# A change to a kernel

A Trainium2 kernel in raw Bass. Each change is traced through the code before it is run; then its result is given, and at the end why.

## The inputs

From the reference program:

~~~python
D_MODEL = 2048
BATCH = 1
SEQ = 256
DEPTH = 1
MIX_WIDTH = D_MODEL
POOL_WIDTH = MIX_WIDTH // 2
POOL_WINDOWS = (2, 4, 8, 16)
POOL_GROUP = POOL_WIDTH // len(POOL_WINDOWS)
ATTN_WIDTH = MIX_WIDTH - POOL_WIDTH
HEAD_DIM = 128
N_HEADS = ATTN_WIDTH // HEAD_DIM
DILATED_PATTERNS = ((128, 1), (512, 4), (2048, 16))
MAX_WINDOW = max(w for w, _ in DILATED_PATTERNS)
Q_BLOCK = 128
IN_WIDTH = POOL_WIDTH + 3 * ATTN_WIDTH
D_FF = 4 * D_MODEL
NORM_EPS = 1e-6
N_BRANCH = 4
BRANCH_WIDTH = 512
EPS = 1e-6
N_MOD = 6
DA_HEADS = 4
DA_QK_DIM = 64
DA_V_DIM = 128
N_BUCKETS = 32
MAX_DISTANCE = 128
ML_HEADS = 4
ML_DIM = 128
ML_CONV = 4
GLA_HEADS = 4
GLA_DK = 64
GLA_DV = 128
GLA_RANK = 16
GLA_TAU = 16.0
CHUNK = 64
S5_CH = 16
S5_GROUPS = BRANCH_WIDTH // S5_CH
S5_STATE = 64
FFN_HIDDEN = -(-(8 * D_MODEL) // (3 * 256)) * 256
DA_QK_W = DA_HEADS * 2 * DA_QK_DIM
DA_V_W = DA_HEADS * DA_V_DIM
ML_W = ML_HEADS * ML_DIM
GLA_K_W = GLA_HEADS * GLA_DK
GLA_V_W = GLA_HEADS * GLA_DV
def setup_inputs(seed=0):
    out = dict(first_inputs(seed))
    for name, value in second_inputs(seed + 1).items():
        if name != "x":
            out[name + "_2"] = value
    return out
def setup_inputs(seed=0):
    import zlib
    import numpy as np
    out = dict(_drawn_inputs(seed))
    spreads = {}
    factors = {'ada_b_2': 3.315,
     'norm_g_2': 7.569,
     'gla_ba_2': 6.012,
     's5_a_re_2': 64.0,
     's5_a_im_2': 64.0,
     's5_log_dt_2': 64.0,
     's5_b_re_2': 64.0,
     's5_b_im_2': 64.0,
     's5_c_re_2': 64.0,
     's5_c_im_2': 64.0,
     's5_glu_b_2': 64.0,
     'b_gate_2': 36.443,
     'rel_bias_2': 7.784}
    for name, (base, spread) in spreads.items():
        noise = np.random.default_rng([zlib.crc32(name.encode()), seed]).standard_normal(out[name].shape)
        drawn = base * np.exp(spread * noise) if base else spread * noise
        out[name] = __import__('jax').numpy.asarray(drawn.astype(out[name].dtype))
    for name, factor in factors.items():
        out[name] = (out[name] * factor).astype(out[name].dtype)
    return out
~~~

## The kernel

This version passes the check below. Parts that the changes do not touch are left out, as marked.

~~~python
from contextlib import ExitStack
import numpy as np
import concourse.bass as bass
from concourse import mybir
F32 = mybir.dt.float32
F32R = mybir.dt.float32r
ALU = mybir.AluOpType
ACT = mybir.ActivationFunctionType
AX_X = mybir.AxisListType.X
P = 128
S = 256
D = 2048
KT = D // P
TT = S // P
EPS = 1e-6
NEG = -1e30
UK = 2
COLS = 512
FT = COLS // P
RAW = 4
LEAD = 4
UA = KT // UK
UB = FT // UK
D_FF = 4 * D
FFN = 5632
MLP_SUPER = D_FF // COLS
FFN_SUPER = FFN // COLS
R_IN, R_OUT, R_MLP, R_IN2, R_GATE, R_OUT2, R_FFN = 0, 8, 12, 44, 56, 76, 80
# ... lines 29 to 32 left out
R_END_H = H_FFN + 3 * FFN_SUPER
# ... lines 34 to 42 left out
BR_HEADS = 4
# ... lines 44 to 67 left out
G_IN, G_OUT, G_MLP, G_IN2, G_GATE, G_OUT2, G_FFN = 0, 1, 2, 10, 11, 13, 14
ADA_AHEAD = 4
ADA_FIRST = [9 + k * 17 // 15 for k in range(KT)]
ADA_ONE = [j for j in range(24) if j % 3 != 2]
# ... lines 72 to 78 stand in the diff
for _n, _w in (("ident", P), ("dist", CW), ("count", CW), ("causal", P), ("levels", len(GLA_LEVELS) * P),
               ("poolfix", len(POOL_WINDOWS) * POOL_PAD), ("s5c", 32), ("rowsel", BR_HEADS * P)):
    CONST[_n] = (_at, _w)
    _at += _w
# ... lines 83 to 116 left out
    for part, n in enumerate(("s5_b_re_2", "s5_b_im_2")):
# ... lines 118 to 154 left out
SEMS = """const_in gain_turned gain_ready vec_in tokens_in small_in x_turned cs_ready lam_sums lam_exps
bias_rows_ready bias_psum bias_copied bias_in hi_ready lo_ready unit_done drained0 drained1 sq_ready sum_ready
var_ready std_ready normed hop_hi hop_ready tok_sums tok_var tok_guess half_done inv_psum xT_ready gain_rows wide_in mix_read
pool_w_in pooled pool_psum pool_ready a_scores a_masked a_negmax a_exp a_probs a_probsT_psum a_probsT
a_out_psum a_out hid_sq hid_turned hid_hi hid_ready ada_used mod_psum mod_summed mod_ready small_w_in gates_ready d_scores
d_masked d_negmax d_exp d_probs d_probsT_psum d_probsT d_out_psum d_out branch_ready hn_sq hn_sum
hn_var hn_std m_conv m_silu m_absz m_log m_rows m_bc m_BT m_qk m_A m_E m_S m_ST_psum m_ST m_out_psum
# ... lines 162 to 168 stand in the diff
        return ctx.enter_context(nc.sbuf_tensor(name, shape, dt))
    sem = {n: ctx.enter_context(nc.semaphore(n)) for n in SEMS}
    x_in = [ctx.enter_context(nc.semaphore(f"x_in{i}")) for i in range(4)]
    raw_landed = [ctx.enter_context(nc.semaphore(f"raw_landed{i}")) for i in range(RAW)]
    ada_landed = [ctx.enter_context(nc.semaphore(f"ada_landed{i}")) for i in range(ADA_RING)]
    drained = [sem["drained0"], sem["drained1"]]
# ... lines 175 to 179 left out
    hid_hi = sb("hid_hi_part", [P, 2, FT, S], F32R)
    hid_lo = sb("hid_lo_part", [P, 2, FT, S], F32R)
# ... lines 182 to 189 left out
    mod = sb("mod", [P, 6 * KT])
    mod_sum = sb("mod_sum", [P, ADA_F])
    gains = sb("gains", [P, P])
    gain5, gain6, gain7, gain8 = (gains[:, i * KT:(i + 1) * KT] for i in range(1, 5))
    gain_rows = arena[:, 71, 0:P]
    sums = sb("token_sums", [P, 6, TT, 4])
    tok_var, tok_guess, tok_inv = (sb(n, [P, 6 * TT]) for n in ("tok_var", "tok_guess", "tok_inv"))
# ... lines 197 to 215 left out
    PS = [ctx.enter_context(nc.psum_tensor(f"ps{i}", [P, 512], F32)) for i in range(8)]
    SETS = [(PS[0], PS[1]), (PS[2], PS[3])]
# ... lines 218 to 223 left out
    def T(t, n=None):
        return arena[:, t, :] if n is None else arena[:, t:t + n, :]
# ... lines 226 to 247 left out
    def span(t, off, n):
        return arena[:, :, :].rearrange("p a b -> p (a b)")[:, t * S + off:t * S + off + n]
    x_tok = flat(x[:, :, :]).rearrange("p (t d) -> p t d", t=TT)
    def tok(t, n):
        return span(t, 0, TT * n).rearrange("p (t d) -> p t d", t=TT)
    def part(c):
        return slice(c * COLS, (c + 1) * COLS)
    HID_TOK, SILU_TOK, PROD_TOK = tok(0, COLS), tok(16, COLS), tok(20, COLS)
    Y_TOK, SCALED_TOK = tok(32, D), tok(0, D)
    MIX_TOK, ACC_TOK, LAST_TOK = tok(0, D), tok(0, D), tok(32, D)
    wide = span(48, 0, D)
    XT = 16
# ... lines 260 to 262 left out
    STAGGER = LEAD
    MIX_COL, NEXT_COL = (8, 1), (0, 9)
    SUM_X, SUM_MLP, SUM_MID, SUM_Y, SUM_MIX, SUM_FFN = range(6)
    def inverse(i, t):
        return tok_inv[:, TT * i + t:TT * i + t + 1]
# ... lines 268 to 278 left out
    TURNED = {3: 0, 5: 4, 7: 14}
# ... lines 280 to 283 left out
    def _(sp):
# ... lines 285 to 290 left out
        def load(R, j, src, cond=True):
            if cond:
                sp.wait_ge(sem["lo_ready"], R * 8 + (j - RAW + 1))
            sp.dma_start(w_raw[:, j % RAW], src).then_inc(raw_landed[j % RAW], 16)
        def load_gate_rows(g):
            sp.wait_ge(sem["gate_bias"], g + 1)
            row = a["b_gate_2"][0][g // 4:g // 4 + 1, part(g % 4)]
            for at in (0, 32):
                sp.dma_start(gate_raw[at:at + 1, :], row).then_inc(sem["gate_rows_in"], 16)
# ... lines 300 to 361 left out
                    sp.wait_ge(sem["lo_ready"], (R_IN2 + 3) * 8 + q - RAW + 1)
# ... lines 363 to 396 left out
        R = R_FFN + 2 + 3 * (FFN_SUPER - 3)
        for j in range(6 * UA):
            ada(ADA_LAST, j, G_FFN, ada_cols(G_FFN))
            c, q = FFN_SUPER - 3 + j // (3 * UA), j % (3 * UA)
# ... lines 401 to 403 left out
            else:
                n, k = (q - 2 * UA) // UB, q % UB
                load(R, j, w_ffn_out[UB * c + k, :, :, n * COLS:(n + 1) * COLS])
# ... lines 407 to 415 stand in the diff
    def _(pe):
        def mm(o, w, r, start=True, stop=True):
            return nc.tensor.matmul(o, w, r, start=start, stop=stop, skip_group_check=True)
        def unit(R, j, s, hi, lo, k0, first, last, ftiles=FT):
            pe.wait_ge(sem["lo_ready"], R * 8 + (j + 1))
            slot = j % LEAD
            for f in range(ftiles):
                o = SETS[s][f // 2][:, (f % 2) * S:(f % 2 + 1) * S]
# ... lines 424 to 428 left out
            m.then_inc(sem["unit_done"], 1)
        def early_unit(j, s, last):
# ... lines 431 to 439 left out
            pe.wait_ge(sem["lo_ready"], R_IN * 8 + (j + 1))
# ... lines 441 to 444 left out
            m.then_inc(sem["unit_done"], 1)
        def token_unit(R, j, s, hi, lo, k0, first, last):
            pe.wait_ge(sem["lo_ready"], R * 8 + (j + 1))
# ... lines 448 to 454 left out
            m.then_inc(sem["unit_done"], 1)
        def token_half(j, s, t, hi, lo, k0, first, last):
            slot, o, rows = j % LEAD, SETS[s][t][:], slice(t * P, (t + 1) * P)
            for k in range(UK):
                mm(o, hi[:, k0 + k, rows], w_hi[:, slot, k, :], start=first and k == 0, stop=False)
                mm(o, hi[:, k0 + k, rows], w_lo[:, slot, k, :], start=False, stop=False)
                m = mm(o, lo[:, k0 + k, rows], w_hi[:, slot, k, :], start=False, stop=last and k == UK - 1)
            return m
        def chunk(R, j0, H, s, hi=hop_hi, lo=hop_lo, nu=UA, ftiles=FT, ready=None, between=None):
# ... lines 464 to 470 left out
        def token_chunk(R, j0, H, s, hi=hop_hi, lo=hop_lo, nu=UA, ready=None, between=None):
            pe.wait_ge(drained[s], H + 1)
            for q in range(nu):
                if ready:
                    ready(q)
                token_unit(R, j0 + q, s, hi, lo, UK * q, q == 0, q == nu - 1)
                if between:
                    between(j0 + q)
# ... lines 479 to 492 left out
            m.then_inc(sem["x_turned"], 1)
        def turn_hidden(src, m, sig, count):
            pe.wait_ge(sig, count)
            pe.wait_ge(sem["hid_ready"], m)
# ... lines 497 to 514 left out
        def modulation(used, spare=4):
            pe.wait_ge(sem["ada_used"], used)
            for f in range(ADA_F):
                m = nc.tensor.transpose(PS[(7, spare)[f // 3]][:, (f % 3) * P:(f % 3 + 1) * P], span(ADA_ACC, f * P, P), ident)
            m.then_inc(sem["mod_psum"], 1)
# ... lines 520 to 533 left out
                pe.wait_ge(sem["inverse_ready"], 1)
# ... lines 535 to 562 left out
                        pe.wait_ge(sem["mod_ready"], G_IN + 1)
# ... lines 564 to 600 left out
                        pe.wait_ge(sem["xT_ready"], TURNED[3] + c)
# ... lines 602 to 611 left out
        def down(R, j0, H, s0, par, ready, between=None):
            pe.wait_ge(sem["hid_ready"], ready)
            for n in range(4):
                s = (s0 + n) % 2
                token_chunk(R, j0 + UB * n, H + (s0 + n) // 2, s, hid_hi[:, par], hid_lo[:, par], UB, between=between)
# ... lines 617 to 619 left out
                pe.wait_ge(sem["xT_ready"], TURNED[3] + 3)
# ... lines 621 to 627 left out
        token_chunk(R_MLP, 0, H_MLP, 0, ready=last_rows)
        with pe.Fori(0, MLP_SUPER // 2 - 1) as i:
            R, H = R_MLP + 1 + 4 * i, H_MLP + 5 * i
# ... lines 631 to 637 left out
        R, H = R_MLP + 29, H_MLP + 35
        token_chunk(R, 0, H, 1, between=turn_at(3, MLP_SUPER - 2))
        down(R, 8, H + 1, 0, 0, MLP_SUPER - 1, between=turn_at(11, MLP_SUPER - 1))
        def turn_half(n, t, src):
            pe.wait_ge(sem["rows_ready"], ROW_SETS[n] + t + 1)
            for b in range(STAGGER):
                if t == 1:
                    pe.wait_ge(sem["xT_ready"], TURNED[n] + b + 1)
                for k in range(2 * b, 2 * b + 2):
                    m = nc.tensor.transpose(PS[4 + b][:, (k % 2) * P:(k % 2 + 1) * P],
                                            src[:, t, k * P:(k + 1) * P], ident)
                m.then_inc(sem["x_turned"], 1)
        def turn_rest(n, c, src):
            pe.wait_ge(sem["rows_ready"], ROW_SETS[n] + c + 1)
            pe.wait_ge(sem["xT_ready"], TURNED[n] + STAGGER + 2 * (c - 1))
            turn_chunk(n, c, src, ((4, 5), (6, 7))[c % 2])
        def staggered_chunk(n, R, H, src, between=None):
            pe.wait_ge(drained[0], H + 1)
            for t in range(TT):
                for q in range(STAGGER):
                    if t == 0:
                        pe.wait_ge(sem["lo_ready"], R * 8 + (q + 1))
# ... lines 660 to 663 left out
                    pe.wait_ge(sem["hop_ready"], HOP[n] + STAGGER * t + q + 1)
                    m = token_half(q, 0, t, hop_hi, hop_lo, UK * q, q == 0, False)
                    if t == 1:
                        m.then_inc(sem["unit_done"], 1)
            for q in range(STAGGER, UA):
                pe.wait_ge(sem["hop_ready"], HOP[n] + UK * (q + 1))
                token_unit(R, q, 0, hop_hi, hop_lo, UK * q, False, q == UA - 1)
        def last_group(u):
            if u == 17:
                modulation((G_MLP + MLP_SUPER // 2) * KT)
# ... lines 674 to 694 stand in the diff
            if u == 12:
                pe.wait_ge(sem["gain_ready"], 1)
                pe.wait_ge(sem["xT_ready"], TURNED[5] + 10)
                turn_gain(4)
        staggered_chunk(5, R_IN2, H_IN2, SCALED_TOK)
        for c in range(1, 4):
            chunk(R_IN2, UA * c, H_IN2 + c // 2, c % 2, ftiles=1 if c == 3 else FT, between=gain_steps)
        modulation((G_IN2 + 1) * KT, 6)
        def attention_steps(h):
            def steps(u):
# ... lines 705 to 721 left out
                if q == 5:
                    if h == 0:
                        pe.wait_ge(sem["mod_ready"], G_IN2 + 1)
# ... lines 725 to 875 left out
                pe.wait_ge(sem["merged_kept"], n)
# ... lines 877 to 881 left out
            m.then_inc(sem["merged_turned"], 1)
        for i in range(4):
            R, H = R_GATE + 5 * i, H_GATE + 4 * i
            steps = (gla_steps, s5_steps, lambda u: s5_steps(40 + u), last_steps)[i]
            for n in range(4):
                g = 4 * i + n
                pe.wait_ge(drained[0], H + n + 1)
                pe.wait_ge(sem["gate_bias"], g + 2)
# ... lines 890 to 894 left out
                if n == 0:
                    pe.wait_ge(sem["hid_ready"], i + (MLP_SUPER + 1))
# ... lines 897 to 910 left out
        for q in range(UA - STAGGER, UA):
            pe.wait_ge(sem["lo_ready"], R_OUT2 * 8 + (3 * UA + q + 1))
            m = token_half(3 * UA + q, 1, 0, hop_hi, hop_lo, UK * q, False, q == UA - 1)
        m.then_inc(sem["half_done"], 1)
        for q in range(UA - STAGGER, UA):
            m = token_half(3 * UA + q, 1, 1, hop_hi, hop_lo, UK * q, False, q == UA - 1)
            m.then_inc(sem["unit_done"], 1)
        pe.wait_ge(sem["mod_ready"], G_FFN)
        turn_half(7, 0, Y_TOK)
        base = MLP_SUPER + 4
        staggered_chunk(7, R_FFN, H_FFN, Y_TOK)
        token_chunk(R_FFN, UA, H_FFN, 1)
        def product_turn(at, m, H):
            def steps(u):
                if u == at:
                    turn_hidden(PROD_TOK, m + base, drained[1], H + 2)
            return steps
        def ffn_step(R, H, at, par, m, between=None):
            token_chunk(R, at, H, 0, between=product_turn(at + 3, m, H - 1))
            token_chunk(R, at + UA, H, 1)
            down(R, at + 16, H + 1, 0, par, m + (base + 1), between=between)
        PAIRS = FFN_SUPER // 2 - 1
        with pe.Fori(0, PAIRS) as i:
            for par in range(2):
# ... lines 935 to 952 stand in the diff
            return nc.scalar.activation(o, i, ACT.Copy, scale=scale)
        def split(R, j, first=False, cols=COLS):
            act.wait_ge(raw_landed[j % RAW], (R * (8 // RAW) + j // RAW) * 16 + 16)
            if not first:
                act.wait_ge(sem["unit_done"], R * 8 + (j - LEAD + 1))
            copy(w_hi[:, j % LEAD, :, 0:cols], w_raw[:, j % RAW, :, 0:cols]).then_inc(sem["hi_ready"], 1)
# ... lines 959 to 968 left out
        def squares(n, g, src):
            nc.scalar.activation(T(NORM_SQ[n] + 4 * g, 4), T(src + 4 * g, 4), ACT.Square).then_inc(sem["sq_ready"], 1)
        def token_square(i, c, src, spare):
            for t in range(TT):
                m = nc.scalar.activation(span(spare, t * COLS, COLS), src[:, t, part(c)], ACT.Square, accum_out=sums[:, i, t, c:c + 1])
            return m
        def token_guess(k, i, n=1):
            act.wait_ge(sem["tok_var"], k)
            cols = slice(TT * i, TT * (i + n))
            inverse_root(tok_guess[:, cols], tok_var[:, cols]).then_inc(sem["tok_guess"], 1)
        def evict_turned(n, c, banks, scale, bias=None):
            act.wait_ge(sem["x_turned"], TURNED[n] + c + 1)
# ... lines 981 to 987 left out
            m.then_inc(sem["xT_ready"], 1)
        chained = [0]
        def then(ins):
            chained[0] += 1
            ins.then_inc(sem["act_chain"], 1)
            act.wait_ge(sem["act_chain"], chained[0])
        def inverse_root(o, v):
            return nc.scalar.activation(o, v, ACT.Abs_reciprocal_sqrt)
# ... lines 996 to 1001 left out
            act.wait_ge(sem["xT_ready"], TURNED[n] + b // 2 + 1)
# ... lines 1003 to 1007 left out
        act.wait_ge(sem["cleared"], 1)
# ... lines 1009 to 1019 left out
        def first_mixer(u):
# ... lines 1021 to 1027 left out
                    m.then_inc(sem["tok_sums"], 1)
# ... lines 1029 to 1044 left out
            for h in range(HEADS):
                if u == SCORES_AT[h] + 1:
                    act.wait_ge(sem["a_negmax"], h + 1)
                    e = span(46, CW * (h % 2), CW)
                    for qt, cols in enumerate((slice(0, P), slice(P, CW))):
                        m = nc.scalar.activation(e[:, cols], e[:, cols], ACT.Exp, scale=A_SCALE,
                                                 bias=st[:, h % 2, 2 + qt:3 + qt])
# ... lines 1052 to 1060 left out
            for i, first in enumerate((0, 2)):
                if u == (57, 59)[i]:
                    for g, bank in zip(POOL_ORDER[first:first + 2], ((4, 5), (6, 7))[i]):
                        act.wait_ge(sem["pool_psum"], POOL_ORDER.index(g) + 1)
                        for f in range(2):
                            m = nc.scalar.activation(T(2 * g + f), PS[bank][:, f * S:(f + 1) * S], ACT.Copy,
                                                     scale=vec("pool_scale", 2 * g + f))
# ... lines 1068 to 1098 left out
                act.wait_ge(sem["unit_done"], R_OUT * 8 + 3 * UA + b + 1)
                hi_pair(3, b)
        def hidden_relu(s, H, m):
# ... lines 1102 to 1107 left out
            nc.scalar.activation(T(0, FT), T(0, FT), ACT.Square).then_inc(sem["hid_sq"], 1)
        def hidden_hi(par, m):
# ... lines 1110 to 1112 left out
            i.then_inc(sem["hid_hi"], 1)
        for j in range(UA):
            split(R_MLP, j + LEAD)
            if j == 0:
                act.wait_ge(drained[1], H_MLP + 1)
                token_square(SUM_MLP, 3, x_tok, 40).then_inc(sem["tok_sums"], 1)
# ... lines 1119 to 1124 left out
        act.wait_ge(sem["inverse_ready"], 2)
# ... lines 1126 to 1133 left out
                if j == 23:
                    hidden_relu(0, H_MLP + 5 * i + 3, 2 * i + 2)
        def both_squares(c):
            act.wait_ge(drained[c % 2], H_IN2 - 2 + c // 2 + 2)
# ... lines 1138 to 1151 stand in the diff
            act.wait_ge(sem["tok_var"], k)
            cols = slice(TT * SUM_MID + t, TT * SUM_Y + t + 1, TT)
            inverse_root(tok_guess[:, cols], tok_var[:, cols]).then_inc(sem["tok_guess"], 1)
        def hi_half(n, t, b):
            cols = slice(t * P, (t + 1) * P)
            act.wait_ge(sem["xT_ready"], TURNED[n] + STAGGER * t + b + 1)
            copy(hop_hi[:, 2 * b:2 * b + 2, cols], T(XT + 2 * b, 2)[:, :, cols]).then_inc(sem["hop_hi"], 1)
        def rest_rows(n, c, gain, shift):
            act.wait_ge(sem["x_turned"], TURNED[n] + 2 * STAGGER + c - 1)
# ... lines 1161 to 1164 left out
            m.then_inc(sem["xT_ready"], 1)
            act.wait_ge(sem["xT_ready"], TURNED[n] + 2 * STAGGER + c - 1)
            for b in (2 * c, 2 * c + 1):
                copy(hop_hi[:, 2 * b:2 * b + 2], T(XT + 2 * b, 2)).then_inc(sem["hop_hi"], 2)
        for j in range(3 * UA - LEAD):
            split(R_MLP + 29, j + LEAD)
            if j in (4, 12):
                hidden_hi(0 if j == 4 else 1, MLP_SUPER - (2 if j == 4 else 1))
            if j == 7:
# ... lines 1174 to 1196 stand in the diff
                act.wait_ge(sem["small_w_in"], 16 * 2 * (q + RAW))
        def projection_unit(c, q):
            ahead = (UA * c + q + LEAD) // UA
            if ahead == 3:
                narrow_wait(ahead, (q + LEAD) % UA)
            split(R_IN2, UA * c + q + LEAD, cols=P if ahead == 3 else COLS)
# ... lines 1203 to 1222 left out
        for h in range(BR_HEADS):
            c = 4 + h
            for q in range(UA):
                projection_unit(c, q)
                if q in (1, 2):
# ... lines 1228 to 1230 left out
                    for qt, cols in enumerate((slice(0, P), slice(P, CW))):
                        i = nc.scalar.activation(e[:, cols], e[:, cols], ACT.Exp, bias=st[:, 0, 2 * m + qt:2 * m + qt + 1],
                                                 accum_out=st[:, 1, 2 * m + qt:2 * m + qt + 1])
# ... lines 1234 to 1252 left out
        def gate_bias_hi(g):
            act.wait_ge(sem["gate_rows_in"], 32 * (g + 1))
            copy(gate_hi[ROWS, g % 2, :], gate_raw[ROWS, :]).then_inc(sem["gate_bias_hi"], 1)
# ... lines 1256 to 1309 left out
                act.wait_ge(sem["hid_ready"], MLP_SUPER + 1)
# ... lines 1311 to 1336 left out
        def last_steps(u):
# ... lines 1338 to 1340 left out
            if u == 3:
                act.wait_ge(sem["s_glu_psum"], 1)
                for f in range(4):
                    m = nc.scalar.activation(T(28 + f), PS[4 + f // 2][:, (f % 2) * S:(f % 2 + 1) * S], ACT.Sigmoid,
                                             bias=vec("s5_glu_b_2", f))
# ... lines 1346 to 1362 left out
                            act.wait_ge(sem["hid_ready"], MLP_SUPER + 2)
# ... lines 1364 to 1374 left out
                    act.wait_ge(sem["merged_turned"], n + 1)
                    act.wait_ge(sem["hid_ready"], MLP_SUPER + 4)
                    for b in range(2):
                        m = copy(T(16 + FT * n + 2 * b, 2), halves(PS[5 + b][:]))
                    m.then_inc(sem["merged_kept"], 1)
                if i == 3 and j in (37, 38):
                    for n in ((0, 1), (2,))[j - 37]:
                        act.wait_ge(sem["merged_kept"], n + 1)
# ... lines 1383 to 1387 left out
        def row_guess(k, col, n=1):
            act.wait_ge(sem["tok_var"], k)
            inverse_root(tok_guess[:, col:col + n], tok_var[:, col:col + n]).then_inc(sem["tok_guess"], 1)
# ... lines 1391 to 1393 left out
                act.wait_ge(sem["merged_turned"], 4)
# ... lines 1395 to 1403 left out
        act.wait_ge(sem["half_done"], 3)
# ... lines 1405 to 1409 left out
            act.wait_ge(sem["res_ready"], h + 1)
            m = row_square(0, h, 59 + 4 * h)
        m.then_inc(sem["tok_sums"], 1)
        act.wait_ge(sem["unit_done"], R_FFN * 8)
# ... lines 1414 to 1419 left out
        for h in range(2):
            act.wait_ge(sem["res_ready"], 3 + h)
            m = row_square(1, h, 24 + 4 * h)
        m.then_inc(sem["tok_sums"], 1)
# ... lines 1424 to 1447 left out
        R, m = R_FFN + 2 + 6 * PAIRS, 2 * PAIRS + MLP_SUPER
        for j in range(48):
            split(R, j + LEAD)
            if j % 24 == 4:
                hidden_hi(j // 24, m + j // 24)
            if j % 24 == 7:
# ... lines 1454 to 1469 stand in the diff
        steps = [0]
        def then(ins):
            steps[0] += 1
            ins.then_inc(sem["dve_chain"], 1)
            dve.wait_ge(sem["dve_chain"], steps[0])
        def stt(o, i0, scalar, i1, op0, op1, **k):
            return V.scalar_tensor_tensor(o, i0, scalar, i1, op0, op1, **k)
        def split(R, j, cols=COLS):
            dve.wait_ge(sem["hi_ready"], R * 8 + (j + 1))
            V.tensor_tensor(w_lo[:, j % LEAD, :, 0:cols], w_raw[:, j % RAW, :, 0:cols],
                            w_hi[:, j % LEAD, :, 0:cols].bitcast(F32), ALU.subtract).then_inc(sem["lo_ready"], 1)
        def halves(ap):
            return ap.rearrange("p (a b) -> p a b", a=2)
        def add_tokens(R, j, s, at, c):
            dve.wait_ge(sem["unit_done"], R * 8 + (j + 1))
# ... lines 1485 to 1491 left out
        def token_variance(k, i, sig, count):
            dve.wait_ge(sig, count)
            v = tok_var[:, TT * i:TT * (i + 1)]
            then(V.reduce_sum(v, sums[:, i], axis=AX_X))
            V.tensor_scalar(v, v, 1.0 / D, EPS, ALU.mult, ALU.add).then_inc(sem["tok_var"], 1)
        def token_inverse(k, i, n=1):
            cols = slice(TT * i, TT * (i + n))
            dve.wait_ge(sem["tok_guess"], k)
            then(newton(tok_inv[:, cols], tok_var[:, cols], tok_guess[:, cols]))
        def norm(n, src, gain, midway=None):
# ... lines 1502 to 1525 left out
        V.memset(bias_all[:], 1.0).then_inc(sem["dve_chain"], 1)
        steps[0] += 1
        dve.wait_ge(sem["dve_chain"], 1)
        dve.sem_inc(drained[0], 1)
        dve.sem_inc(drained[1], 1)
        dve.sem_inc(sem["cleared"], 1)
# ... lines 1532 to 1567 left out
        def modulation(g, spare=4):
            dve.wait_ge(sem["mod_psum"], g + 1)
            for b in range(2):
                m = V.reduce_sum(mod_sum[:, 3 * b:3 * b + 3], PS[(7, spare)[b]][:, 0:3 * P].rearrange("p (f n) -> p f n", f=3),
                                 axis=AX_X)
            m.then_inc(sem["mod_summed"], 1)
            dve.wait_ge(sem["mod_summed"], g + 1)
            vg, r, _ = VEC["ada_b_2"]
            cols = bass.ds(g * ADA_F, ADA_F)
            V.tensor_tensor(mod[:, cols], mod_sum[:], vecs[:, bass.ds(g * ADA_F + (vg * P + r), ADA_F)],
                            ALU.add).then_inc(sem["mod_ready"], 1)
        def first_mixer(u):
            for h in range(HEADS):
# ... lines 1581 to 1592 left out
                if u == SCORES_AT[h] + 2:
                    dve.wait_ge(sem["a_exp"], h + 1)
                    for qt, cols in enumerate(QT):
                        m = stt(s[:, cols], s[:, cols], 1.0, C("count")[:, cols], ALU.mult, ALU.mult,
                                accum_out=stat[:, 4 + qt:5 + qt])
# ... lines 1598 to 1603 left out
            dve.wait_ge(sem["unit_done"], R_IN * 8 + UA * (p + 1))
# ... lines 1605 to 1643 left out
        def s5_outputs():
            wide = [P, 16, S5_CH]
# ... lines 1646 to 1676 left out
                token_variance(1, SUM_X, sem["tok_sums"], 1)
# ... lines 1678 to 1682 left out
                m.then_inc(sem["inverse_ready"], 1)
# ... lines 1684 to 1713 left out
        def hidden_lo(par, m):
            dve.wait_ge(sem["hid_hi"], m + 1)
# ... lines 1716 to 1718 left out
            i.then_inc(sem["hid_ready"], 1)
        def down_ends(R, j, j0, s0, at):
            q = j - j0
            if 0 <= q < 4 * UB and q % UB == UB - 1:
                n = q // UB
                add_tokens(R, j, (s0 + n) % 2, at, n)
        for j in range(UA):
# ... lines 1726 to 1729 left out
            if j == 4:
                token_variance(2, SUM_MLP, sem["tok_sums"], 2)
            if j == 5:
                token_inverse(2, SUM_MLP)
                dve.sem_inc(sem["inverse_ready"], 1)
        with dve.Fori(0, MLP_SUPER // 2 - 1) as i:
            R, H = R_MLP + 1 + 4 * i, H_MLP + 5 * i
            for j in range(4 * UA):
# ... lines 1738 to 1741 left out
                down_ends(R, j, 24, 1, x_tok)
                ada(ADA_ONE, j, i + G_MLP)
                if j == 28:
                    modulation(i + G_MLP)
        dve.wait_ge(sem["mod_ready"], G_MLP + MLP_SUPER // 2 - 1)
        then(stt(gain5, mod[:, KT:2 * KT], 1.0, vec("norm_g_2", 0, KT), ALU.add, ALU.mult))
        V.tensor_tensor(gain6, mod[:, 2 * KT:3 * KT], vec("norm_g_2", KT, KT), ALU.mult).then_inc(sem["gain_ready"], 1)
        dve.wait_ge(sem["gain_ready"], 1)
# ... lines 1750 to 1755 stand in the diff
            m.then_inc(sem["xT_ready"], 1)
        def lo_half(n, t, b):
            cols = slice(t * P, (t + 1) * P)
            dve.wait_ge(sem["hop_hi"], HOP[n] + STAGGER * t + b + 1)
            V.tensor_tensor(hop_lo[:, 2 * b:2 * b + 2, cols], T(XT + 2 * b, 2)[:, :, cols],
                            hop_hi[:, 2 * b:2 * b + 2, cols].bitcast(F32), ALU.subtract).then_inc(sem["hop_ready"], 1)
        def gained(t, n):
            return V.tensor_tensor(Y_TOK[:, t, part(n)], x_tok[:, t, part(n)], wide[:, part(n)], ALU.mult)
        for j in range(3 * UA - LEAD):
# ... lines 1765 to 1768 left out
            down_ends(R_MLP + 29, j, 8, 0, x_tok)
            ada(ADA_TAIL, j, G_MLP + MLP_SUPER // 2 - 1)
            if j == 18:
                modulation(G_MLP + MLP_SUPER // 2 - 1)
            if j in (17, 19):
                n = j // 19
# ... lines 1775 to 1790 stand in the diff
            mid, both = (tok_var[:, TT * i + t:TT * i + t + 1] for i in (SUM_MID, SUM_Y))
            dve.wait_ge(sem["tok_sums"], k)
            V.reduce_sum(mid, sums[:, SUM_MID, t], axis=AX_X)
            then(V.reduce_sum(both, sums[:, SUM_Y, t], axis=AX_X))
            V.tensor_scalar(both, both, 1.0 / D, None, ALU.mult)
            then(V.tensor_scalar(mid, mid, 1.0 / D, EPS, ALU.mult, ALU.add))
            stt(both, mid, EPS, both, ALU.mult, ALU.add).then_inc(sem["tok_var"], 1)
        def pair_inverse(k, t):
            cols = slice(TT * SUM_MID + t, TT * SUM_Y + t + 1, TT)
            dve.wait_ge(sem["tok_guess"], k)
            then(newton(tok_inv[:, cols], tok_var[:, cols], tok_guess[:, cols]))
        def mid_scaled(t, cols):
            return V.tensor_scalar(SCALED_TOK[:, t, cols], Y_TOK[:, t, cols], inverse(SUM_Y, t), None, ALU.mult)
# ... lines 1804 to 1836 stand in the diff
            ahead = (UA * c + q + LEAD) // UA
            split(R_IN2, UA * c + q + LEAD, cols=P if ahead == 3 else COLS)
        for j in range(4 * UA):
# ... lines 1840 to 1850 left out
        def attention_scores(h, m):
# ... lines 1852 to 1855 left out
            stt(s, PS[4 + m][:, 0:CW], DA_SCALE, span(28, h * CW, CW), ALU.mult, ALU.add).then_inc(sem["d_masked"], 1)
# ... lines 1857 to 1876 left out
            dve.wait_ge(sem["gate_bias_hi"], g + 1)
            V.tensor_tensor(gate_hi[32:33, g % 2, :], gate_raw[32:33, :], gate_hi[32:33, g % 2, :].bitcast(F32),
                            ALU.subtract).then_inc(sem["gate_bias"], 1)
# ... lines 1880 to 1922 left out
        def mlstm_scores(h):
# ... lines 1924 to 1926 left out
            for qt, cols in enumerate(QT):
                m = stt(e[:, cols], PS[5][:, cols], ML_SCALE, e[:, cols], ALU.mult, ALU.mult,
                        accum_out=st[:, 1, 4 + qt:5 + qt])
# ... lines 1930 to 1954 left out
                    V.memset(gate_raw[ROWS, :], 0.0).then_inc(sem["gate_bias"], 1)
# ... lines 1956 to 2096 left out
        for i in range(4):
            R, H = R_GATE + 5 * i, H_GATE + 4 * i
# ... lines 2099 to 2104 left out
                                    ALU.subtract).then_inc(sem["hid_ready"], 1)
# ... lines 2106 to 2109 left out
                    dve.wait_ge(sem["unit_done"], R * 8 + (j + 1))
# ... lines 2111 to 2128 left out
        def row_variance(col, i, t, n):
            v = tok_var[:, col:col + 1]
            then(V.reduce_sum(v, sums[:, i, t, 0:n], axis=AX_X))
            return V.tensor_scalar(v, v, 1.0 / D, EPS, ALU.mult, ALU.add)
        def row_inverse(k, col, n=1):
            dve.wait_ge(sem["tok_guess"], k)
            cols = slice(col, col + n)
            then(newton(tok_inv[:, cols], tok_var[:, cols], tok_guess[:, cols]))
# ... lines 2137 to 2139 left out
                ALU.mult, ALU.add).then_inc(sem["res_ready"], 1)
# ... lines 2141 to 2160 left out
        dve.wait_ge(sem["mod_ready"], G_FFN)
# ... lines 2162 to 2164 left out
        row_variance(MIX_COL[0], SUM_MIX, 0, 4).then_inc(sem["tok_var"], 1)
# ... lines 2166 to 2173 left out
        dve.wait_ge(sem["tok_sums"], 5)
        row_variance(NEXT_COL[0], SUM_X, 0, 2).then_inc(sem["tok_var"], 1)
        gained_mix(3, 1).then_inc(drained[1], 1)
        row_inverse(6, NEXT_COL[0], 2)
        scaled(0, half(0)).then_inc(sem["rows_ready"], 1)
# ... lines 2179 to 2189 left out
        dve.wait_ge(sem["tok_sums"], 6)
        row_variance(NEXT_COL[1], SUM_X, 1, 2).then_inc(sem["tok_var"], 1)
        split(R_FFN, 3)
        row_inverse(7, NEXT_COL[1])
        scaled(1, half(0)).then_inc(sem["rows_ready"], 1)
        lo_half(7, 0, 3)
        scaled(0, part(2))
        scaled(1, part(2)).then_inc(sem["rows_ready"], 1)
# ... lines 2198 to 2204 left out
        scaled(1, part(3)).then_inc(sem["rows_ready"], 1)
# ... lines 2206 to 2215 left out
        dve.wait_ge(sem["cleared"], 2)
        dve.wait_ge(sem["unit_done"], R_FFN * 8 + 2 * UA)
        product(H_FFN)
        PAIRS = FFN_SUPER // 2 - 1
        with dve.Fori(0, PAIRS) as i:
            R, H = R_FFN + 2 + 6 * i, H_FFN + 1 + 6 * i
            for j in range(48):
# ... lines 2223 to 2226 left out
                if j % 24 == 15:
                    dve.wait_ge(sem["unit_done"], R * 8 + (j + 1))
                    product(H + 3 * par)
                down_ends(R, j, 24 * par + 16, 0, ACC_TOK)
        R, H, m0 = R_FFN + 2 + 6 * PAIRS, H_FFN + 1 + 6 * PAIRS, MLP_SUPER + 2 * PAIRS
        for j in range(48):
# ... lines 2233 to 2236 left out
            if j % 24 == 15:
                dve.wait_ge(sem["unit_done"], R * 8 + (j + 1))
                product(H + 3 * par)
            if j == 45:
# ... lines 2241 to 2270 stand in the diff
        steps = [0]
        def then(ins):
            steps[0] += 1
            ins.then_inc(sem["pool_chain"], 1)
            pool.wait_ge(sem["pool_chain"], steps[0])
        def small(o, i):
            pool.dma_start(o, i).then_inc(sem["small_in"], 16)
        pool.wait_ge(sem["cleared"], 1)
        pool.wait_ge(sem["lo_ready"], 12)
# ... lines 2280 to 2290 left out
        pool.dma_start(bias_scratch[:].rearrange("h p j -> p h j"),
                       span(32, 0, BR_HEADS * 384).rearrange("p (h j) -> p h j", h=BR_HEADS)).then_inc(sem["scratch_out"], 16)
        pool.wait_ge(sem["scratch_out"], 16)
# ... lines 2294 to 2299 left out
        for g in POOL_ORDER:
# ... lines 2301 to 2313 left out
            scale = C("poolfix", lo=g * pad, n=pad).unsqueeze(1).to_broadcast([P, 2, pad])
# ... lines 2315 to 2339 left out
            pool.wait_ge(sem["hid_ready"], 3 * t + 1)
# ... lines 2341 to 2349 left out
            pool.wait_ge(sem["hid_ready"], 3 * t + 2)
            table_level(t, 6)
            pool.wait_ge(sem["hid_ready"], 3 * t + 3)
# ... lines 2353 to 2358 left out
        bias = span(28, 0, BR_HEADS * CW).rearrange("p (h j) -> p h j", h=BR_HEADS)
# ... lines 2360 to 2364 left out
                           gain_rows[32 + 32 * i:32 + 32 * i + KT, :]).then_inc(sem["scratch_out"], 16)
            pool.wait_ge(sem["scratch_out"], 16 * i + 32)
        gain_out(0)
        pool.wait_ge(sem["mod_ready"], G_IN2 + 1)
# ... lines 2369 to 2406 left out
        pool.wait_ge(sem["res_ready"], 4)
        pool.wait_ge(sem["hop_ready"], HOP[7] + KT)
        G.memset(T(0, KT), 0.0).then_inc(sem["cleared"], 1)
# ... lines 2410 to 2438 left out
~~~

## The check

Each version is built for the chip and then run in the instruction-level simulator with its race detector on. The run must end, and the outputs must be finite and agree with the reference within bounds. A version can fail by a data race, a semaphore race, a deadlock, NaN or inf, wrong values, a read of memory that it has not written, or a refusal by the build. The simulator fills memory that was never written with NaN and refuses most reads of bytes that still belong to an earlier tile.

## Change 1, to the kernel above

~~~diff
--- before.py
+++ after.py
@@ -72,7 +72,7 @@
 ADA_TAIL = list(range(KT))
 ADA_OUT = [k * 3 // 2 for k in range(KT)]
 ADA_GATE = [2 + 18 * g + k for g in range(2) for k in range(KT)]
-ADA_LAST = [22 * g + k + k // 4 for g in range(2) for k in range(KT)]
+ADA_LAST = [20 * g + k + k // 8 for g in range(2) for k in range(KT)]
 CW = P + S
 CONST = {}
 _at = 0
@@ -162,7 +162,7 @@
 m_out m_sig g_z_psum g_z g_absz g_log g_arg g_exp g_qk g_att_psum g_att_read g_att g_x_copied
 g_out_psum g_out g_sig s_dt s_trig s_sin s_pow s_spilled s_in0 s_in1 s_c0 s_c1 s_bu_psum s_bu s_first s_x
 s_y_psum s_y s_z s_glu_psum s_glu glu_in x_normed x_parked x_back op_hi sig_free merged_hi merged_ready res_ready stored
-gate_rows_in gate_bias_hi gate_bias merged_turned merged_kept mid_added mid_gained act_chain dve_chain pool_chain scratch_out rows_ready inverse_ready cleared""".split()
+gate_rows_in gate_bias_hi gate_bias merged_turned merged_kept half_added half_gained act_chain dve_chain pool_chain scratch_out rows_ready inverse_ready cleared""".split()
 def two_blocks(nc, a, consts, columns, x_by_dim, s5_in, s5_blocks, out):
     ctx = ExitStack()
     def sb(name, shape, dt=F32):
@@ -407,9 +407,9 @@
         for n in range(4):
             for k in range(UB):
                 load(R_FFN + 3 * FFN_SUPER - 1, UB * n + k, w_ffn_out[UB * (FFN_SUPER - 1) + k, :, :, n * COLS:(n + 1) * COLS])
-        for c in range(4):
-            for t in range(TT):
-                sp.wait_ge(sem["res_ready"], 4 + TT * c + t + 1)
+        for t in range(TT):
+            for c in range(4):
+                sp.wait_ge(sem["res_ready"], 4 + 4 * t + c + 1)
                 sp.dma_start(out[0, t * P:(t + 1) * P, part(c)], LAST_TOK[:, t, part(c)]).then_inc(sem["stored"], 16)
         sp.wait_ge(sem["stored"], 16 * 8)
     @block.tensor
@@ -674,21 +674,25 @@
         pe.wait_ge(sem["hid_ready"], MLP_SUPER)
         for n in range(2):
             token_chunk(R, 16 + UB * n, H + 3, n, hid_hi[:, 1], hid_lo[:, 1], UB, between=last_group)
-        for n in range(2):
-            pe.wait_ge(drained[n], H + 5)
-        pe.wait_ge(sem["mod_ready"], G_IN2)
-        for t in range(TT):
-            for q in range(STAGGER):
-                n, k = 2 + q // UB, q % UB
-                if t == 0:
-                    pe.wait_ge(sem["lo_ready"], R * 8 + (20 + q + 1))
-                elif q == 3:
-                    turn_half(5, 0, SCALED_TOK)
-                m = token_half(20 + q, n % 2, t, hid_hi[:, 1], hid_lo[:, 1], UK * k, k == 0, k == UB - 1)
-                if t == 1:
-                    m.then_inc(sem["unit_done"], 1)
-                elif k == UB - 1:
-                    m.then_inc(sem["half_done"], 1)
+        def tiled_down(R, j0, H, hi, lo, before_last=None):
+            for t in range(TT):
+                for q in range(STAGGER):
+                    n, k = 2 + q // UB, q % UB
+                    if t == 0:
+                        if k == 0:
+                            pe.wait_ge(drained[n % 2], H + 1)
+                        pe.wait_ge(sem["lo_ready"], R * 8 + (j0 + q + 1))
+                    elif q == 3 and before_last:
+                        before_last()
+                    m = token_half(j0 + q, n % 2, t, hi, lo, UK * k, k == 0, k == UB - 1)
+                    if t == 1:
+                        m.then_inc(sem["unit_done"], 1)
+                    elif k == UB - 1:
+                        m.then_inc(sem["half_done"], 1)
+        def turn_first():
+            pe.wait_ge(sem["mod_ready"], G_IN2)
+            turn_half(5, 0, SCALED_TOK)
+        tiled_down(R, 20, H + 4, hid_hi[:, 1], hid_lo[:, 1], turn_first)
         def turn_gain(bank):
             nc.tensor.transpose(PS[bank][:, 0:P], gains[:], ident).then_inc(sem["gain_turned"], 1)
         def gain_steps(u):
@@ -935,18 +939,21 @@
                 ffn_step(R_FFN + 2 + 6 * i, H_FFN + 1 + 6 * i + 3 * par, 24 * par, par, 2 * i + par)
         R, H = R_FFN + 2 + 6 * PAIRS, H_FFN + 1 + 6 * PAIRS
         def last_groups(u):
-            if u in (20, 42):
-                modulation((G_FFN + 1 + u // 42) * KT)
+            if u in (18, 38):
+                modulation((G_FFN + 1 + u // 38) * KT)
             if u == 43:
                 turn_hidden(PROD_TOK, 2 * PAIRS + 2 + base, drained[1], H + 5)
-            if u == 45:
+            if u == 41:
                 pe.wait_ge(sem["gain_ready"], 2)
                 turn_gain(4)
         ffn_step(R, H, 0, 0, 2 * PAIRS, between=last_groups)
         token_chunk(R, 24, H + 3, 0, between=product_turn(27, 2 * PAIRS + 1, H + 2))
-        token_chunk(R, 24 + UA, H + 3, 1)
+        token_chunk(R, 24 + UA, H + 3, 1, between=last_groups)
         down(R, 40, H + 4, 0, 1, 2 * PAIRS + 1 + (base + 1), between=last_groups)
-        down(R, 48, H + 6, 0, 0, base + FFN_SUPER)
+        pe.wait_ge(sem["hid_ready"], base + FFN_SUPER)
+        for n in range(2):
+            token_chunk(R, 48 + UB * n, H + 6, n, hid_hi[:, 0], hid_lo[:, 0], UB)
+        tiled_down(R, 52, H + 7, hid_hi[:, 0], hid_lo[:, 0])
     @block.scalar
     def _(act):
         def copy(o, i, scale=1.0):
@@ -1138,14 +1145,14 @@
             if c == 0:
                 act.wait_ge(sem["s_spilled"], 16 * S5_TILES)
             token_square(SUM_MID, c, x_tok, (16, 24, 4, 16)[c])
-            act.wait_ge(sem["mid_gained"], c + 1)
+            act.wait_ge(sem["half_gained"], c + 1)
             return token_square(SUM_Y, c, Y_TOK, (20, 28, 8, 20)[c])
         def half_square(n, t, spare):
             k = 2 * t + n - 2
             cols = part(n)
-            act.wait_ge(sem["mid_added"], k + 1)
+            act.wait_ge(sem["half_added"], k + 1)
             nc.scalar.activation(span(spare, 0, COLS), x_tok[:, t, cols], ACT.Square, accum_out=sums[:, SUM_MID, t, n:n + 1])
-            act.wait_ge(sem["mid_gained"], 2 + k + 1)
+            act.wait_ge(sem["half_gained"], 2 + k + 1)
             return nc.scalar.activation(span(spare + 2, 0, COLS), Y_TOK[:, t, cols], ACT.Square,
                                         accum_out=sums[:, SUM_Y, t, n:n + 1])
         def pair_guess(k, t):
@@ -1174,23 +1181,34 @@
                 hidden_relu(1, H_MLP + 35, MLP_SUPER - 1)
             if j == 18:
                 both_squares(0)
+        def act_turned_half(n, t, b, gain, shift):
+            act.wait_ge(sem["x_turned"], TURNED[n] + STAGGER * t + b + 1)
+            act.wait_ge(sem["xT_ready"], TURNED[n] + STAGGER * t + b)
+            for k in range(2 * b, 2 * b + 2):
+                m = nc.scalar.activation(T(XT + k)[:, t * P:(t + 1) * P], PS[4 + b][:, (k % 2) * P:(k % 2 + 1) * P], ACT.Identity,
+                                         scale=gain[:, k:k + 1], bias=mod[:, shift * KT + k:shift * KT + k + 1])
+            m.then_inc(sem["xT_ready"], 1)
         both_squares(1)
         half_square(2, 0, 4)
         half_square(3, 0, 8).then_inc(sem["tok_sums"], 1)
         pair_guess(3, 0)
         split(R_IN2, 0)
-        half_square(2, 1, 24)
         split(R_IN2, 1)
         hi_half(5, 0, 0)
+        act_turned_half(5, 0, 1, gain5, 0)
         hi_half(5, 0, 1)
+        half_square(2, 1, 24)
+        split(R_IN2, 2)
+        hi_half(5, 0, 2)
         half_square(3, 1, 28).then_inc(sem["tok_sums"], 1)
-        hi_half(5, 0, 2)
+        act_turned_half(5, 0, 3, gain5, 0)
         hi_half(5, 0, 3)
+        split(R_IN2, 3)
         pair_guess(4, 1)
-        split(R_IN2, 2)
-        split(R_IN2, 3)
-        for b in range(STAGGER):
+        for b in (0, 2):
             hi_half(5, 1, b)
+            act_turned_half(5, 1, b + 1, gain5, 0)
+            hi_half(5, 1, b + 1)
         rest_rows(5, 2, gain5, 0)
         def narrow_wait(c, q):
             if (c, q) in ((3, 0), (3, RAW)):
@@ -1454,16 +1472,23 @@
                 silu()
             if j == 44:
                 hidden_hi(0, m + 2)
-            if j == 46:
+            if j == 42:
                 act.wait_ge(sem["gain_turned"], 2)
                 copy(gain_rows[64:64 + KT, :], PS[4][64:64 + KT, 0:P]).then_inc(sem["gain_rows"], 1)
+        inverse_root(tok_guess[:, TT * SUM_MID:TT * SUM_MID + 1], tok_var[:, TT * SUM_MID:TT * SUM_MID + 1])
         for j in range(UA - LEAD):
             split(R + 6, j + LEAD)
-        for c in range(4):
-            act.wait_ge(drained[c % 2], R_END_H - 2 + c // 2 + 2)
-            m = token_square(SUM_FFN, c, ACC_TOK, (24, 28, 56, 60)[c])
-        m.then_inc(sem["tok_sums"], 1)
-        token_guess(8, SUM_FFN)
+        for c in range(2):
+            act.wait_ge(drained[c], R_END_H)
+            token_square(SUM_FFN, c, ACC_TOK, (24, 28)[c])
+        def final_square(n, t, spare):
+            act.wait_ge(sem["half_added"], 4 + 2 * t + n - 2 + 1)
+            return nc.scalar.activation(span(spare, 0, COLS), ACC_TOK[:, t, part(n)], ACT.Square,
+                                        accum_out=sums[:, SUM_FFN, t, n:n + 1])
+        for t in range(TT):
+            final_square(2, t, 56 + 4 * t)
+            final_square(3, t, 58 + 4 * t).then_inc(sem["tok_sums"], 1)
+            row_guess(8 + t, TT * SUM_FFN + t)
     @block.vector
     def _(dve):
         V = nc.vector
@@ -1750,6 +1775,7 @@
         dve.wait_ge(sem["wide_in"], 16)
         def turned_half(n, t, b, gain, shift):
             dve.wait_ge(sem["x_turned"], TURNED[n] + STAGGER * t + b + 1)
+            dve.wait_ge(sem["xT_ready"], TURNED[n] + STAGGER * t + b)
             for k in range(2 * b, 2 * b + 2):
                 m = V.tensor_scalar(T(XT + k)[:, t * P:(t + 1) * P], PS[4 + b][:, (k % 2) * P:(k % 2 + 1) * P],
                                     gain[:, k:k + 1], mod[:, shift * KT + k:shift * KT + k + 1], ALU.mult, ALU.add)
@@ -1775,16 +1801,16 @@
                 dve.wait_ge(drained[n], H_IN2)
                 for t in range(TT):
                     m = gained(t, n)
-                m.then_inc(sem["mid_gained"], 1)
+                m.then_inc(sem["half_gained"], 1)
         def last_part(n, t):
             k = 2 * t + n - 2
             if t == 0:
                 dve.wait_ge(sem["half_done"], n - 1)
             else:
                 dve.wait_ge(sem["unit_done"], (R_MLP + 29) * 8 + 20 + UB * (n - 1))
-            V.tensor_tensor(x_tok[:, t, part(n)], SETS[n % 2][t][:], x_tok[:, t, part(n)], ALU.add).then_inc(sem["mid_added"], 1)
-            dve.wait_ge(sem["mid_added"], k + 1)
-            gained(t, n).then_inc(sem["mid_gained"], 1)
+            V.tensor_tensor(x_tok[:, t, part(n)], SETS[n % 2][t][:], x_tok[:, t, part(n)], ALU.add).then_inc(sem["half_added"], 1)
+            dve.wait_ge(sem["half_added"], k + 1)
+            gained(t, n).then_inc(sem["half_gained"], 1)
             if t == 1:
                 dve.sem_inc(drained[n % 2], 1)
         def pair_variance(k, t):
@@ -1804,33 +1830,30 @@
         last_part(2, 0)
         last_part(3, 0)
         pair_variance(3, 0)
-        last_part(2, 1)
         pair_inverse(3, 0)
         mid_scaled(0, half(0)).then_inc(sem["rows_ready"], 1)
         split(R_IN2, 0)
-        for b in range(2):
-            turned_half(5, 0, b, gain5, 0)
+        turned_half(5, 0, 0, gain5, 0)
+        last_part(2, 1)
         lo_half(5, 0, 0)
-        last_part(3, 1)
+        turned_half(5, 0, 2, gain5, 0)
         split(R_IN2, 1)
         lo_half(5, 0, 1)
-        for b in range(2, STAGGER):
-            turned_half(5, 0, b, gain5, 0)
+        last_part(3, 1)
+        lo_half(5, 0, 2)
+        split(R_IN2, 2)
+        lo_half(5, 0, 3)
         pair_variance(4, 1)
-        lo_half(5, 0, 2)
-        lo_half(5, 0, 3)
-        split(R_IN2, 2)
+        split(R_IN2, 3)
         pair_inverse(4, 1)
         mid_scaled(1, half(0)).then_inc(sem["rows_ready"], 1)
-        split(R_IN2, 3)
         mid_scaled(0, part(2))
         mid_scaled(1, part(2)).then_inc(sem["rows_ready"], 1)
         turned_half(5, 1, 0, gain5, 0)
-        turned_half(5, 1, 1, gain5, 0)
-        for b in range(STAGGER):
+        lo_half(5, 1, 0)
+        turned_half(5, 1, 2, gain5, 0)
+        for b in range(1, STAGGER):
             lo_half(5, 1, b)
-            if b < 2:
-                turned_half(5, 1, b + 2, gain5, 0)
         mid_scaled(0, part(3))
         mid_scaled(1, part(3)).then_inc(sem["rows_ready"], 1)
         def projection_unit(c, q):
@@ -2241,30 +2264,52 @@
                 hidden_lo(0, m0 + 2)
             down_ends(R, j, 24 * par + 16, 0, ACC_TOK)
             ada(ADA_LAST, j, G_FFN)
-            if j in (21, 43):
-                modulation(G_FFN + j // 43)
-            if j == 43:
+            if j in (19, 39):
+                modulation(G_FFN + j // 39)
+            if j == 39:
                 dve.wait_ge(sem["mod_ready"], ADA_GROUPS)
                 V.tensor_tensor(gain8, mod[:, 5 * KT:6 * KT], vec("norm_g_2", 3 * KT, KT),
                                 ALU.mult).then_inc(sem["gain_ready"], 1)
         R = R + 6
+        for j in range(UA - LEAD):
+            split(R, j + LEAD)
+            down_ends(R, j, 0, 0, ACC_TOK)
+        def final_gain(n, t):
+            return V.tensor_tensor(LAST_TOK[:, t, part(n)], ACC_TOK[:, t, part(n)], wide[:, part(n)], ALU.mult)
+        def final_part(n, t):
+            k = 2 * t + n - 2
+            if t == 0:
+                dve.wait_ge(sem["half_done"], 3 + n - 1)
+            else:
+                dve.wait_ge(sem["unit_done"], R * 8 + LEAD + UB * (n - 1))
+            V.tensor_tensor(ACC_TOK[:, t, part(n)], SETS[n % 2][t][:], ACC_TOK[:, t, part(n)], ALU.add).then_inc(sem["half_added"], 1)
+            dve.wait_ge(sem["half_added"], 4 + k + 1)
+            then(final_gain(n, t))
+        def result(t, c):
+            stt(LAST_TOK[:, t, part(c)], LAST_TOK[:, t, part(c)], inverse(SUM_FFN, t), x_tok[:, t, part(c)],
+                ALU.mult, ALU.add).then_inc(sem["res_ready"], 1)
         dve.wait_ge(sem["wide_in"], 48)
-        for j in range(UA):
-            if j < UA - LEAD:
-                split(R, j + LEAD)
-            down_ends(R, j, 0, 0, ACC_TOK)
-            if j % UB == UB - 1:
-                n = j // UB
-                dve.wait_ge(drained[n % 2], R_END_H - 2 + n // 2 + 2)
-                for t in range(TT):
-                    m = V.tensor_tensor(LAST_TOK[:, t, part(n)], ACC_TOK[:, t, part(n)], wide[:, part(n)], ALU.mult)
-        then(m)
-        token_variance(8, SUM_FFN, sem["tok_sums"], 7)
-        token_inverse(8, SUM_FFN)
+        for n in range(2):
+            dve.wait_ge(drained[n], R_END_H)
+            for t in range(TT):
+                then(final_gain(n, t))
+        cols = [TT * SUM_FFN + t for t in range(TT)]
+        final_part(2, 0)
+        final_part(3, 0)
+        dve.wait_ge(sem["tok_sums"], 7)
+        row_variance(cols[0], SUM_FFN, 0, 4).then_inc(sem["tok_var"], 1)
+        row_inverse(8, cols[0])
+        result(0, 0)
+        result(0, 1)
+        final_part(2, 1)
+        final_part(3, 1)
+        result(0, 2)
+        dve.wait_ge(sem["tok_sums"], 8)
+        row_variance(cols[1], SUM_FFN, 1, 4).then_inc(sem["tok_var"], 1)
+        result(0, 3)
+        row_inverse(9, cols[1])
         for c in range(4):
-            for t in range(TT):
-                stt(LAST_TOK[:, t, part(c)], LAST_TOK[:, t, part(c)], inverse(SUM_FFN, t), x_tok[:, t, part(c)],
-                    ALU.mult, ALU.add).then_inc(sem["res_ready"], 1)
+            result(1, c)
     @block.gpsimd
     def _(pool):
         G = nc.gpsimd
~~~

### Trace

**Step 1. The diff in order.**
- `ADA_LAST`: stride 20 per group and a gap every 8, giving 0..7, 9..16, 20..27, 29..36.
- Semaphores `mid_added`/`mid_gained` become `half_added`/`half_gained`.
- SP stores `out` token-half first, on `res_ready`.
- PE: `tiled_down`, used at the MLP tail and again at the FFN tail; touches PS0 to PS3, `drained`, `half_done`, `unit_done`.
- PE `last_groups`: modulations at 18 and 38, `turn_gain` at 41; `between` added to the chunk at 32.
- ACT: `act_turned_half` takes the odd `b`; reordered splits and squares; gain copy at 42; an extra `inverse_root`; `final_square`.
- DVE: `turned_half` waits `xT_ready`; even `b` only for set 5; a new tail with `final_part` and `result`.

**Step 2. ADA_LAST and ADA_ACC.** Group 0 ends at j=16, and DVE runs `modulation` at j=19, which waits `mod_psum`. Can group 1 overwrite `ADA_ACC` before PE has transposed it? Its first use is j=20, after that wait, so no.

PE calls `last_groups(18)` from the `down` over 16..23 and `last_groups(38)` from the chunk over 32..39, which now carries `between`. At u=38 PE waits for 16 more `ada_used`, reached at DVE j=36. There DVE needs split 40, and ACT's split 40 waits for unit 36. Unit 36 precedes unit 38, so there is no cycle. The same count at u=18 needs unit 16.

SP now meets eight consecutive ada loads. The ring test in `ada` and `ADA_RING` are left out. `ADA_TAIL` is sixteen consecutive entries, but its SP side is not printed, so a small doubt remains about ring depth.

**Step 3. Banks 4 and 7 at u=38, 41, 43.** Modulation writes PS7 and PS4. At u=38 the `hid_ready` wait of the next `down` has not come yet. Does `turn_hidden` at 27 use those banks? Its body is left out. In the old order modulation wrote PS4/PS7 at 42 and `turn_hidden` followed at 43 with no wait on `mod_summed`, while DVE reduced those banks at j=43. Had the banks been shared, that version would have collided, and it passed, so `turn_hidden` appears to use others.

`turn_gain(4)` at 41 waits `gain_ready` 2. DVE increments that at j=39 after `mod_ready` is full, hence after both reductions of PS4. ACT copies PS4 at j=42 after `gain_turned` 2, and nothing printed writes PS4 afterwards. DVE at j=39 needs unit 39 for `product`, which PE completes before the `down` at 40. The order is sound.

**Step 4. First `tiled_down`.** `H + 4` gives waits for `drained[0]` and `drained[1]` at `H + 5`, as before, each now at its own k==0. `mod_ready` moves to just before `turn_half(5, 0)`, whose banks 4..7 it protects. At t=0, `half_done` becomes 1 and 2; at t=1, units 20..22 complete, then the turn, then 23.

The turn needs `rows_ready` from DVE: `last_part(2,0)`, `last_part(3,0)`, variance, inverse, scale. Those need `half_done` 2 and ACT's two half squares, and nothing from unit 23. `last_part(2,1)` waits 22 units, already done. ACT's splits 0, 1, 2 of `R_IN2` wait `unit_done` 349, 350, 351, being units 20, 21, 22. Split 3 needs unit 23, which comes after the turn and waits on no eviction. No deadlock.

**Step 5. Interleaving for set 5, t=0, with `TURNED[5]`=4.**
- DVE b=0: waits `x_turned` 5, `xT_ready` 4; makes 5.
- ACT `hi_half` waits 5; b=1 waits 5, makes 6; `hi_half` waits 6.
- DVE `last_part(2,1)`, `lo_half` 0, then b=2 waits 6, makes 7.
- ACT `half_square(2,1,24)` wants `half_added` 3 and `half_gained` 5, both from that `last_part`. Split 2 and `hi_half` 2 (7) follow.
- DVE split 1, `lo_half` 1, `last_part(3,1)`, then `lo_half` 2.
- ACT `half_square(3,1)` wants `half_added` 4, given before DVE's `lo_half` 2; b=3 waits 7, makes 8.
- DVE `lo_half` 3 wants `hi_half` 3; `pair_variance(4,1)` wants `tok_sums` 4; split 3 wants ACT split 3; `pair_inverse` wants `pair_guess(4,1)`, which ACT issues after split 3.

Every wait of one queue on the other is met by something earlier there. For t=1 the counts run 9 (DVE), 10 (ACT), 11 (DVE), 12 (ACT), each behind the previous count.

**Step 6. Can two incrementers of `xT_ready` confuse a waiter?** Each side waits `TURNED + 4t + b` before producing the next count, so increments are strictly ordered. `turn_rest(5, 2)` waits 10, which means banks 4 and 5 of t=1 are read; `turn_rest(5, 3)` waits 12 for banks 6 and 7. For set 7 the new DVE wait starts at 14 = 4+8+2, exactly set 5's total, and later ones follow earlier evictions.

**Step 7. Operands of `act_turned_half`.** `gain5` and `mod` columns are fp32 per-partition operands of an ACTIVATE reading PSUM and writing SBUF. The Trainium skill's ScalarE page allows pointer scale and bias. DVE wrote `gain5` under `then`, before `rows_ready`; PE waited for that before `x_turned`. ACT and DVE read different banks (5, 7 against 4, 6), and the PSUM page names collisions only within a bank. Scratch tiles 24 to 31 do not meet tiles 16 to 23 of `XT`.

**Step 8. Final `tiled_down`.** H is `H_FFN + 25`, so `H + 8` = `R_END_H`. The chunks for n=0, 1 wait `H + 7`; DVE's four-trip loop runs `down_ends` at j=1 and 3, raising both `drained` to `R_END_H`. Slots 52..55 map to 0..3, the splits 4..7 of `R + 6`; `lo_ready` numbering agrees since 6*8 = 48. `half_done` stood at 3 (`act.wait_ge(sem["half_done"], 3)`), so it becomes 4 and 5; `3 + n - 1` gives 4 and 5. `LEAD + UB*(n-1)` gives 6 and 8 units. DVE reads PS0 while PE writes PS2 or PS1: separate banks.

**Step 9. Tail counts.** `half_added` holds 4 beforehand; ACT waits 5, 6, 7, 8 and DVE supplies them in that order. `tok_sums` was 6, becoming 7 and 8. `tok_var` and `tok_guess` were 7 (the old tail used 8), becoming 8 and 9. ACT's `row_guess(8)` precedes `final_square(2,1)`, while DVE issues `final_part(2,1)` after using guess 8: no cycle. Columns 10 and 11 lie within 12. ACT's four partial sums are written in queue order before each increment.

Every `final_gain` is under `then`, so `result` reads completed `LAST_TOK`; inverses come through `then` as well. The VectorE page warns about unsynchronised read-after-write, and these waits answer it. `res_ready` runs 5..12 in order t, c, matching SP's `4 + 4 * t + c + 1`.

**Step 10. The extra `inverse_root`.** It writes `tok_guess` column 4 and reads `tok_var` column 4, both filled by the t=0 pair step long before. The tail uses 10 and 11, and the mixing columns are 8, 1, 0, 9. It is harmless. Spares 56..63 are the range the old tail used.

**Step 11. Forecast.** No printed line leads to a failure. The riskiest new access is ACT's read of PS5 and PS7 beside DVE's evictions, closed by `act.wait_ge(sem["xT_ready"], TURNED[n] + STAGGER * t + b)` and its DVE twin. The remaining doubt is the unseen ada ring and the banks of `turn_hidden`. A pass is expected.

Verdict before the run: it passes the check (chance of passing: 86 in 100).

### Result

The version passed the check. It also gave the right result on a Trainium2 chip.

## Why change 1 passed

A near version deadlocked:

~~~text
DeadlockException: Deadlock detected!
simulate(): machine quiescent with 21 timeline(s) still parked — deadlock:
  core 0 I-11784: parked on SemWait { wait: SyncWait { sync_type: semaphore, id: 102, ant_name: Some("gain_ready"), wait_mode: sem_ge_imm, wait_value: Some(2), wait_reg: None }, receive_overhead_ns: 29 }
  core 0 I-14684: parked on SemWait { wait: SyncWait { sync_type: semaphore, id: 116, ant_name: Some("unit_done"), wait_mode: sem_ge_imm, wait_value: Some(891), wait_reg: None }, receive_overhead_ns: 8 }
[cut]
~~~

From that version to this one:

~~~diff
--- before.py
+++ after.py
@@ -949,5 +949,5 @@
         ffn_step(R, H, 0, 0, 2 * PAIRS, between=last_groups)
         token_chunk(R, 24, H + 3, 0, between=product_turn(27, 2 * PAIRS + 1, H + 2))
-        token_chunk(R, 24 + UA, H + 3, 1)
+        token_chunk(R, 24 + UA, H + 3, 1, between=last_groups)
         down(R, 40, H + 4, 0, 1, 2 * PAIRS + 1 + (base + 1), between=last_groups)
         pe.wait_ge(sem["hid_ready"], base + FFN_SUPER)
~~~

`last_groups` acts only when its exact `u` is passed. The change moved the second modulation from u=42 to u=38: `if u in (18, 38):`. The `down` calls given `between=last_groups` pass u=16 to 23 and 40 to 47, so 38 falls in `token_chunk(R, 24 + UA, H + 3, 1, between=last_groups)`, which covers 32 to 39. That argument makes the transposes run.

The near version lacked it. PE never issued `modulation((G_FFN + 2) * KT)`, so `mod_psum` stayed one short. DVE at j=39 then likely parks in `modulation(G_FFN + j // 39)`; the message is cut before any such line. So `gain_ready` never reaches 2, and PE parks after unit 41 on `pe.wait_ge(sem["gain_ready"], 2)`, the first parked wait in the message. ACT's split at j=42 waits for `unit_done` 106*8 + 43 = 891, the second parked wait: unit 42 sits behind the parked PE.

With the argument there is no cycle. PE's wait after unit 38 needs DVE's j=36 ada step, whose split needs only unit 36. DVE's `product` at j=39 needs unit 39, which follows the transposes and waits on none of this. The rule, that a wait needs an increment some engine really issues, comes from the code and the message.

The trace in hindsight. The forecast was right. Step 2 decided it: it placed `last_groups(38)` in "the chunk over 32..39, which now carries `between`" and showed that neither wait makes a cycle; step 3 followed `gain_ready` to j=39. Step 11 put the riskiest access elsewhere, in ACT's read of PS5 and PS7, though the near version broke at `between`. Step 2's doubt over the ring test in `ada` and step 3's inference on the banks of `turn_hidden` rested on left-out lines; the simulator pass shows that neither made a fault there, though not which banks `turn_hidden` uses, and the run reported on the chip gave the right result.

To carry over. When a step fired by an exact unit index is moved, list the index ranges of every call that receives the callback and check that the new index falls in one, before any wait that depends on it.
